# A change to a kernel

A Trainium2 kernel in raw Bass. Each change is traced through the code before it is run; then its result is given, and at the end why.

## The inputs

From the reference program:

~~~python
D_MODEL = 1024
BATCH = 1
SEQ = 256
DEPTH = 2
N_EVEN = (DEPTH + 1) // 2
N_ODD = DEPTH // 2
EPS = 1e-6
GDN_HEADS = D_MODEL // 256
GDN_DK = 128
GDN_DV = 128
GDN_CONV = 4
GDN_CHUNK = 64
SB_HEADS = D_MODEL // 128
SB_DH = 64
SB_BLOCK = 128
RET_HEADS = D_MODEL // 256
RET_DK = 256
RET_DV = 512
RET_CHUNK = 128
ROPE_BASE = 10000.0
FFN_HIDDEN = ((8 * D_MODEL // 3 + 255) // 256) * 256
GDN_QK = GDN_HEADS * GDN_DK
GDN_VW = GDN_HEADS * GDN_DV
SB_W = SB_HEADS * SB_DH
HYB_SPLITS = (GDN_QK, GDN_QK, GDN_VW, GDN_VW, GDN_HEADS, GDN_HEADS, SB_W, SB_W, SB_W)
HYB_IN = sum(HYB_SPLITS)
CONV_CH = 2 * GDN_QK + GDN_VW
MIX_W = GDN_VW + SB_W
RET_QK = RET_HEADS * RET_DK
RET_VW = RET_HEADS * RET_DV
RET_SPLITS = (RET_QK, RET_QK, RET_VW, RET_VW)
RET_IN = sum(RET_SPLITS)
MIX_WIDTH = D_MODEL
LRU_WIDTH = MIX_WIDTH // 2
LRU_BLOCKS = 8
LRU_BLOCK_DIM = LRU_WIDTH // LRU_BLOCKS
CONV_WIDTH = 4
LRU_C = 8.0
N_HEADS = 8
HEAD_DIM = (MIX_WIDTH - LRU_WIDTH) // N_HEADS
def setup_inputs(seed=0):
    out = dict(first_inputs(seed))
    for name, value in second_inputs(seed + 1).items():
        if name != "x":
            out[name + "_2"] = value
    return out
def setup_inputs(seed=0):
    import zlib
    import numpy as np
    out = dict(_drawn_inputs(seed))
    spreads = {}
    factors = {'sb_q_norm': 4.908,
     'sb_k_norm': 5.047,
     'lru_ba_2': 24.877,
     'lru_bx_2': 8.0,
     'cmp_pos_k_2': 33.556,
     'cmpk_b1_2': 50.342,
     'cmpk_b2_2': 64.0,
     'cmp_pos_v_2': 4.536,
     'cmpv_b1_2': 6.725,
     'cmpv_b2_2': 4.46,
     'gn_lru_g_2': 5.456,
     'gn_nsa_g_2': 5.116}
    for name, (base, spread) in spreads.items():
        noise = np.random.default_rng([zlib.crc32(name.encode()), seed]).standard_normal(out[name].shape)
        drawn = base * np.exp(spread * noise) if base else spread * noise
        out[name] = __import__('jax').numpy.asarray(drawn.astype(out[name].dtype))
    for name, factor in factors.items():
        out[name] = (out[name] * factor).astype(out[name].dtype)
    return out
~~~

## The kernel

This version passes the check below. Parts that the changes do not touch are left out, as marked.

~~~python
from contextlib import ExitStack
import numpy as np
import concourse.bass as bass
from concourse import mybir
F32 = mybir.dt.float32
F32R = mybir.dt.float32r
U32 = mybir.dt.uint32
ALU = mybir.AluOpType
AF = mybir.ActivationFunctionType
AX = mybir.AxisListType
P = 128
T = 256
D = 1024
KD = D // P
# ... lines 15 to 23 left out
NEXP = 128
# ... lines 25 to 29 left out
def _place(table, items):
    at = 0
# ... lines 32 to 52 left out
        self.handle, self.value, self.at, self.known = handle, 0, {}, False
    def up(self, name=None):
        self.value += 1
        if name is not None:
            self.mark(name)
        return self.handle, 1
# ... lines 59 to 61 left out
        self.at[name] = self.value
# ... lines 63 to 72 left out
    def then_inc(self, *a):
        return self
# ... lines 75 to 117 left out
    def get(self, n, shape=None):
        for s in self.spans:
            if s[1] - s[0] >= n:
                v = self.buf[:, s[0]:s[0] + n]
                s[0] += n
                if shape:
                    names = "abcd"[:len(shape)]
                    v = v.rearrange(f"p ({' '.join(names)}) -> p {' '.join(names)}", **dict(zip(names, shape)))
                return v
        raise MemoryError(f"{n} words: {self.spans}")
# ... lines 128 to 132 left out
def bc(v, shape):
    return v.to_broadcast(list(shape))
def quarter(i):
    return slice(i * 128, (i + 1) * 128)
def heads4(v):
    return v.rearrange("p (h t) -> p h t", h=4)
def program(nc, dr, out):
# ... lines 140 to 142 left out
    at = [nc.sbuf_base + (-nc.sbuf_base) % 32]
    def place(name, words, dt=F32, offset=None):
        if offset is None:
            offset = at[0]
            at[0] += 4 * words + (-4 * words) % 32
        return nc.alloc_sbuf_tensor_at(name, [P, words], dt, offset=offset)[:, :]
    o_g = at[0]
    gmem = place("gmem", 32768)
    hid = place("hid_r", 2 * FM * 256, F32R, o_g).rearrange("p (s k t) -> p s k t", s=2, k=FM)
    oT = place("ot_r", 2 * 16 * 256, F32R, o_g).rearrange("p (s k t) -> p s k t", s=2, k=16)
    alr = place("al_r", 3200, F32R, o_g)
    o_cr = at[0]
    cr = place("cr", 1024, F32R)
    crf = place("crf", 1024, F32, o_cr)
# ... lines 157 to 166 stand in the diff
    xs = nc.dram_tensor("xs", [P, 2048], F32, kind="Internal").ap()
    gs = nc.dram_tensor("gs", [NEXP, P, 256], F32, kind="Internal").ap()
# ... lines 169 to 175 stand in the diff
        return PS[:, i, :] if k == 1 else PS[:, i:i + k, :]
    def top(i):
        return gmem[:, 32768 - 1024 * (i + 1):32768 - 1024 * i]
    def col(name, i=0, n=1):
# ... lines 180 to 226 left out
    X = Trio("main", sem)
    N = Trio("norm", sem)
    C = Trio("conv", sem)
    G = Trio("gdn", sem)
    K = Trio("stick", sem)
# ... lines 232 to 234 left out
    L = Trio("lru", sem)
    Q = Trio("route", sem)
    Z = Trio("spread", sem)
# ... lines 238 to 243 left out
    cmp_in, lru_in, att_in, ln1_in, sub_in, ln2_in, xs_out = (
        [sem(f"{n}{l}") for l in range(2)] for n in ("cmp_in", "lru_in", "att_in", "ln1_in", "sub_in", "ln2_in", "xs_out"))
    zeroed, kin_made = Signal(sem("zeroed")), Signal(sem("kin_made"))
    spilled = [sem(f"spilled{i}") for i in range(8)]
    back_in = [sem(f"back_in{i}") for i in range(8)]
    out_sem = sem("out_sem")
    M = Room(gmem, [(0, 32768 - 4096)])
# ... lines 251 to 280 left out
    M = Room(gmem, [(2 * FM * 256, 32768 - 10240)])
# ... lines 282 to 285 left out
    M = Room(gmem, [(0, 32768 - 10240)])
# ... lines 287 to 304 left out
    M = Room(gmem, [(0, 32768)])
# ... lines 306 to 337 left out
    my = gmem[:, 32768 - 2048:32768].rearrange("p (a n) -> p a n", a=2)
    l1g, l1b = crf, ohm
    M = Room(gmem, [(16384, 32768)])
# ... lines 341 to 365 stand in the diff
        return br, a, h0, nh, 128 * (a + 1), st + 1 == len(BANKS) or BANKS[st + 1][0:2] != (br, a)
    def order(s):
        bg = Weave()
# ... lines 369 to 521 left out
    def tensor_program(pe):
# ... lines 523 to 528 left out
        def mm(o, pairs, first=True, final=True, skip=False):
            for i, (a, b) in enumerate(pairs):
                ins = pe.matmul(o, a, b, start=first and i == 0, stop=final and i == len(pairs) - 1,
                                skip_group_check=skip)
            return ins
# ... lines 534 to 543 left out
        def col_unit(o, src):
            j, hi, lo = next_unit()
            hi, lo = (v.rearrange("p (k n) -> p k n", k=KD) for v in (hi, lo))
            mm3(o, [(hi[:, k, :], lo[:, k, :], src[:, 0, k, :], src[:, 1, k, :])
                    for k in range(KD)]).then_inc(*W.pe.up(j))
        def row_unit(banks, src, i, of, n, kn, ku):
            j, hi, lo = next_unit()
            hi, lo = (v.rearrange("p (k n) -> p k n", k=kn) for v in (hi, lo))
# ... lines 552 to 557 left out
        def out_unit(b, src, k, k0, of):
            j, hi, lo = next_unit()
# ... lines 560 to 572 left out
        def modulate(m, q):
            j, hi, lo = next_unit()
# ... lines 575 to 1007 left out
        def mix_out_a(l, n, i):
            if i == 0:
                claim(0, 1)
            pe.wait_ge(*L.dve["lo", l])
# ... lines 1012 to 1014 left out
        def lru_norm(l):
# ... lines 1016 to 1019 left out
            ins.then_inc(*L.pe.up(("ss", l)))
            drained[2] = L.dve["ss", l]
        def mix_sum_a(l, n):
            pass
        def nsa_turn(l, a):
# ... lines 1025 to 1028 left out
            drained[b] = N.dve[("on", l), "lo", a, 1]
        def mix_out(l, k):
            if k == 4:
                claim(2, 3, 4, 5)
                pe.wait_ge(*N.dve[("on", l), "lo", 0, 1])
# ... lines 1034 to 1036 left out
        def layer_norm(tag, src, g, b_, split):
            if split:
                for a in range(2):
                    pe.wait_ge(*N.dve[tag, "x", a])
                    for g_n in range(2):
# ... lines 1042 to 1044 left out
                        drained[b] = N.dve[tag, "lo", a, g_n]
        def peer_start(l):
            pe.wait_ge(*N.dve[("l1", l), "lo", 1, 1])
# ... lines 1048 to 1053 left out
        def peer_scores(l):
            pe.wait_ge(sub_in[l], 32)
            pe.wait_ge(*X.act["pq", l, 7])
            for a in range(2):
                for c4 in range(4):
                    b = 4 + c4
                    claim(b)
                    for j in range(4):
                        i = 4 * c4 + j
                        ins = mm(bank(b)[:, quarter(j)], [(pqT[:, i, quarter(a)], skT[:, i % 2, :])])
                    ins.then_inc(*X.pe.up(("ps", l, a, c4)))
                    drained[b] = X.act["ps", l, a, c4]
        def router(l, a):
# ... lines 1067 to 1069 left out
            pe.wait_ge(*Q.dve["slot", l, a])
            for j in range(3):
                ins = pe.transpose(bank(6)[:, quarter(j)], slot[:, j, :], ident)
            ins.then_inc(*Q.pe.up(("slot", l, a)))
            drained[6] = Q.dve["keep", l, a]
            yield
        def spread(l, a):
            pe.wait_ge(*Q.dve["keep", l, a])
            for i in range(33):
                if i < 32:
                    yield
                if i:
                    g = (i - 1) % 2
                    claim(4 + g)
# ... lines 1084 to 1090 stand in the diff
                        yield
        def peer_u(l, e):
            claim(e % 4)
            col_unit(bank(e % 4)[:, 0:256], xr)
            drained[e % 4] = X.act["gelu", l, e]
        def peer_turn(l):
            claim(0, 1, 2, 3)
        def peer_v(l, e):
            pe.wait_ge(*X.dve["c", l, e])
            c = e % 2
            j, hi, lo = next_unit()
            for a in range(2):
                for n in range(2):
                    v = slice(n * 512, (n + 1) * 512)
                    ins = mm3(bank(2 * a + n), [(ccr[:, c, 0, quarter(a)], ccr[:, c, 1, quarter(a)], hi[:, v], lo[:, v])],
# ... lines 1106 to 1124 left out
    def scalar_program(act):
        n_split = [0]
        def f(o, a, func, **k):
            return act.activation(o, a, func, **k)
        def split():
# ... lines 1130 to 1136 left out
            hi = halves_of(j)[0]
            *first, (a, b, c) = parts_of(j)
            for a_, b_, c_ in first:
                f(hi[:, a_:b_], raws[j % NRAW][:, a_:b_], AF.Identity, scale=c_)
            if c is None:
                f(hi[:, a:b], raws[j % NRAW][:, a:b], AF.Copy).then_inc(*W.act.up(j))
            else:
                f(hi[:, a:b], raws[j % NRAW][:, a:b], AF.Identity, scale=c).then_inc(*W.act.up(j))
        def done():
            return W.pe[n_split[0] - 3]
        def root(T_, name, v):
            act.wait_ge(*T_.dve[name, "var"])
            f(v, v, AF.Sqrt).then_inc(*T_.act.up((name, "root")))
        def softplus(T_, name, v, tmp):
# ... lines 1151 to 1153 left out
            f(a, a, AF.Exp, scale=-1.0).then_inc(*T_.act.up((name, "exp")))
            act.wait_ge(*T_.dve[name, "w"])
            f(q, w, AF.Ln).then_inc(*T_.act.up((name, "ln")))
        def hi_of(tag, dst, a, g, b):
            act.wait_ge(*N.pe[tag, "t", a, g])
            f(dst[:, 0, 4 * g:4 * g + 4, quarter(a)], bank(b).rearrange("p (k t) -> p k t", k=4),
              AF.Copy).then_inc(*N.act.up((tag, "hi", a, g)))
        def prologue():
            act.wait_ge(start_in, 48)
            f(cact, col("c", 0, 8), AF.Silu).then_inc(*X.act.up("cact"))
            act.wait_ge(*X.act.now)
            f(ch, cact, AF.Copy).then_inc(*X.act.up("ch"))
            split()
            split()
            softplus(L, "lam", lam8, lamt)
        def modulate(m, q):
            split()
        def ada_norm(tag):
            h = norms[tag][0]
            ss = small_v[:, 0:2]
# ... lines 1174 to 1176 left out
            for a in range(2):
                f(h[:, a, :], x[:, a, :], AF.Square, accum_out=ss[:, a:a + 1]).then_inc(*N.act.up((tag, "sq", a)))
            root(N, tag, ss)
# ... lines 1180 to 1209 left out
        def gdn():
            for i in range(4):
# ... lines 1212 to 1215 left out
                f(gsq[i].rearrange("p h t -> p (h t)"), qkv[c][:, 2 * j:2 * j + 2, :].rearrange("p a t -> p (a t)"),
                  AF.Square).then_inc(*G.act.up(("sq", i)))
                yield
                yield
                act.wait_ge(*G.dve["eps", i])
# ... lines 1221 to 1227 stand in the diff
            f(beta3, gab[:, :, 4:8], AF.Sigmoid).then_inc(*G.act.up("beta"))
            act.wait_ge(*G.dve["ekd"])
            f(ekd, ekd, AF.Exp).then_inc(*G.act.up("ekd"))
# ... lines 1231 to 1257 left out
                act.wait_ge(*G.pe["o", a])
                f(oab[:, a, 0:512], bank(5 + a), AF.Copy).then_inc(*G.act.up(("o", a)))
            yield
# ... lines 1261 to 1267 stand in the diff
            for lv in range(7):
                yield
                yield
# ... lines 1271 to 1277 left out
        def stick():
            sq, sk, _ = sqkv
            tmp = sk_aT.rearrange("p h t -> p (h t)")[:, 0:1024].rearrange("p (a n) -> p a n", a=2)
            for c in range(2):
                act.wait_ge(*X.act["sqkv", c, 1])
# ... lines 1283 to 1289 stand in the diff
                f(dst[:, :, 128:256], bank(3).rearrange("p (k t) -> p k t", k=4), AF.Copy).then_inc(*K.act.up(("t", c, 1)))
            yield
            for g0 in range(0, 8, 2):
                z = PS[:, 2:4, 0:384]
                act.wait_ge(*K.pe["z", g0])
                if g0:
                    act.wait_ge(*K.dve["sp", g0 - 2])
                f(sk_ta, z, AF.Abs).then_inc(*K.act.up())
                act.wait_ge(*K.act.now)
                f(sk_ta, sk_ta, AF.Exp, scale=-1.0).then_inc(*K.act.up())
                act.wait_ge(*K.act.now)
                f(sk_ta, sk_ta, AF.Ln, bias=1.0).then_inc(*K.act.up(("ln", g0)))
# ... lines 1302 to 1326 left out
        def ffn_in(l, m, i):
            split()
            if i:
                b = m % 3
                s_ = sg[:, m % 4, :]
# ... lines 1332 to 1334 left out
                f(s_, bank(b)[:, 0:256], AF.Silu).then_inc(*X.act.up(("silu", l, m)))
                act.wait_ge(*X.dve["gu", l, m])
                f(hid[:, 0, m, :], s_, AF.Copy).then_inc(*X.act.up(("hid", l, m)))
# ... lines 1338 to 1351 left out
        def ret_products():
            ss = small_v[:, 0:8]
            for hh in range(4):
                for a in range(2):
# ... lines 1356 to 1359 left out
                    f(rob[a][:, e], bank(b), AF.Square,
                      accum_out=ss[:, 4 * a + hh:4 * a + hh + 1]).then_inc(*R.act.up(("sq", hh, a)))
# ... lines 1362 to 1382 left out
        def mix_col(l, i):
# ... lines 1384 to 1389 left out
            for j in range(i - 3 if i == 15 else i - 1, i + 1):
                c = MIX_COLS[j]
                src = bank(j // 2 % 2)[:, 256 * (j % 2):256 * (j % 2) + 256]
                bias = col(f"bin{l}", c)
# ... lines 1394 to 1397 left out
                elif c < 12:
                    f(nqT[:, c - 8, :], src, AF.Identity, bias=qb8[:, 4 * l + c - 8:4 * l + c - 7],
                      scale=0.125).then_inc(*X.act.up(("col", l, j)))
# ... lines 1401 to 1406 left out
        def cmp_hidden(l):
            act.wait_ge(*S.pe["h", l, 1])
            for i in range(2):
# ... lines 1410 to 1412 left out
                else:
                    act.wait_ge(*zeroed[l, "hv"])
                    f(hv4[:, :, :, 0:15], bc(h.unsqueeze(2), [64, 2, 4, 15]), AF.Gelu_apprx_tanh,
                      bias=col(f"b1v{l}")[0:64]).then_inc(*S.act.up(("h", l, 1)))
# ... lines 1417 to 1421 left out
        def lru_decay(l):
            for j, (dst, bias) in enumerate(((ra, "ba"), (ri, "bx"))):
                act.wait_ge(*L.pe["r", l, j])
                for m in range(4):
                    f(dst[:, m, :], PS[:, 4 + 2 * j + m // 2, 256 * (m % 2):256 * (m % 2) + 256], AF.Sigmoid,
                      bias=col(f"{bias}{l}", m)).then_inc(*L.act.up(("r", l, j) if m == 3 else None))
# ... lines 1428 to 1440 left out
        def lru_y(l):
            act.wait_ge(*L.dve["y", l])
            f(xr[:, 0, 0:4, :], gl, AF.Copy).then_inc(*L.act.up(("hi", l)))
            f(ra, gl, AF.Square).then_inc(*L.act.up(("sq", l)))
# ... lines 1445 to 1457 left out
        def att_exp(l, st):
# ... lines 1459 to 1464 left out
            for i in range(nh):
                hh = h0 + i
                f(dst[:, i, :], src[:, i, :], AF.Exp, bias=nmx[:, br, a, hh:hh + 1],
# ... lines 1468 to 1480 left out
        def nsa_turn(l, a):
            act.wait_ge(*S.dve["sum", l, a])
            if a == 0:
                act.wait_ge(*S.act["ss", l, 1])
            f(nscr, onsa[:, a, :], AF.Square, accum_out=rn[:, 2 + a:3 + a]).then_inc(*S.act.up(("ss", l, a)))
            hi_of(("on", l), xr, a, 1, 4 - a)
            if a == 0:
                root(S, ("on", l), rn[:, 2:4])
        def mix_out(l, k):
            split()
        def layer_norm(tag, src, g, b_, split_):
            root(N, tag, small_v[:, 24:28].rearrange("p (a s) -> p a s", s=2)[:, :, 1])
# ... lines 1493 to 1510 left out
        def router(l, a):
# ... lines 1512 to 1514 left out
            gt = slot[:, 2, :].rearrange("p (h k) -> p h k", h=8)
# ... lines 1516 to 1519 left out
        def spread(l, a):
            act.wait_ge(*Q.dve["keep", l, a])
            for i in range(33):
                if i < 32:
                    g = i % 2
                    if i > 1:
                        act.wait_ge(*Z.pe[l, a, i - 2])
                    elif a:
# ... lines 1528 to 1536 stand in the diff
                    yield
        late = []
# ... lines 1539 to 1545 stand in the diff
                spill(l)
# ... lines 1547 to 1555 stand in the diff
            halve(l, 0)
        def halve(l, e):
            act.wait_ge(*X.dve["w", l, e])
            if e >= 2:
                act.wait_ge(*W.pe[base_v[l] + e - 2])
            f(ccr[:, e % 2, 0, :], gel[e % 8], AF.Copy).then_inc(*X.act.up(("c", l, e)))
# ... lines 1562 to 1581 left out
    def vector_program(dve):
        n_split = [0]
        def ts(o, a, s1, s2, op0, op1=None):
            if op1 is None:
                return dve.tensor_scalar(o, a, s1, None, op0)
            return dve.tensor_scalar(o, a, s1, s2, op0, op1)
        def tt(o, a, b, op):
            return dve.tensor_tensor(o, a, b, op)
        def stt(o, a, s, b, op0, op1):
            return dve.scalar_tensor_tensor(out=o, in0=a, scalar=s, in1=b, op0=op0, op1=op1)
        def own(T_):
            dve.wait_ge(*T_.dve.now)
        def split():
# ... lines 1595 to 1598 left out
            hi, lo = halves_of(j)
            dve.wait_ge(*W.act[j])
            *first, (a, b, c) = parts_of(j)
            for a_, b_, c_ in first:
                stt(lo[:, a_:b_], raws[j % NRAW][:, a_:b_], c_, hi[:, a_:b_].bitcast(F32), ALU.mult, ALU.subtract)
            if c is None:
                tt(lo[:, a:b], raws[j % NRAW][:, a:b], hi[:, a:b].bitcast(F32), ALU.subtract).then_inc(*W.dve.up(j))
            else:
                stt(lo[:, a:b], raws[j % NRAW][:, a:b], c, hi[:, a:b].bitcast(F32), ALU.mult,
                    ALU.subtract).then_inc(*W.dve.up(j))
        def done():
            return W.pe[n_split[0] - 3]
        def zero(v, shape=None):
            o = ones[:, 0:1]
            for _ in range(len(shape or ()) - 2):
                o = o.unsqueeze(2)
            return ts(v, bc(o, shape or [v.shape[0], v.shape[1]]), 0.0, None, ALU.mult)
        def root(T_, name, v, scale, eps):
            own(T_)
            ts(v, v, scale, eps, ALU.mult, ALU.add).then_inc(*T_.dve.up((name, "var")))
            dve.wait_ge(*T_.act[name, "root"])
            dve.reciprocal(v, v).then_inc(*T_.dve.up((name, "rstd")))
        def newton(T_, name, y, v, t):
            own(T_)
            dve.tensor_single_scalar(t.bitcast(U32), v.bitcast(U32), 1, ALU.logical_shift_right).then_inc(*T_.dve.up())
            own(T_)
            ts(y.bitcast(U32), t.bitcast(U32), -1.0, float(0x5f3759df), ALU.mult, ALU.add).then_inc(*T_.dve.up())
            for i in range(3):
# ... lines 1627 to 1629 left out
                stt(t, t, -0.5, v, ALU.mult, ALU.mult).then_inc(*T_.dve.up())
                own(T_)
                stt(y, t, 1.5, y, ALU.add, ALU.mult).then_inc(*T_.dve.up(name if i == 2 else None))
        def softplus(T_, name, v, tmp):
# ... lines 1634 to 1636 left out
            stt(a, v, -1.0, v, ALU.mult, ALU.max).then_inc(*T_.dve.up((name, "abs")))
            dve.wait_ge(*T_.act[name, "exp"])
            ts(w, a, 1.0, None, ALU.add).then_inc(*T_.dve.up((name, "w")))
            dve.wait_ge(*T_.act[name, "ln"])
            ts(w, w, -1.0, None, ALU.add).then_inc(*T_.dve.up())
# ... lines 1642 to 1660 left out
        def prologue():
# ... lines 1662 to 1668 left out
            for l in range(2):
                ts(lam8[:, 4 * l:4 * l + 4], col(f"lam{l}", 0, 4), -1.0, None, ALU.mult).then_inc(*L.dve.up())
                ts(qb8[:, 4 * l:4 * l + 4], col(f"bin{l}", 8, 4), 0.125, None, ALU.mult).then_inc(*L.dve.up())
            softplus(L, "lam", lam8, lamt)
            own(L)
            ts(lam8, lam8, -8.0, None, ALU.mult).then_inc(*L.dve.up("lam"))
        def modulate(m, q):
# ... lines 1676 to 1684 left out
            if m == 3 and q == 3:
                own(X)
                stt(hy_aa, hy_aa, 1.0, hy_nm, ALU.add, ALU.mult).then_inc(*X.dve.up())
        def ada_norm(tag):
            h, sh, aa = norms[tag]
            ss = small_v[:, 0:2]
# ... lines 1691 to 1703 left out
            root(N, tag, ss, 1.0 / D, EPS) if tag != "hyb" else root_first(tag, ss)
            for a in range(2):
                own(N)
                stt(h[:, a, :], x[:, a, :], ss[:, a:a + 1], aa, ALU.mult, ALU.mult).then_inc(*N.dve.up())
# ... lines 1708 to 1712 left out
        def root_first(name, v):
            ts(v, v, 1.0 / D, EPS, ALU.mult, ALU.add).then_inc(*N.dve.up((name, "var")))
            dve.wait_ge(*N.act[name, "root"])
# ... lines 1716 to 1718 left out
        def conv(c):
            dve.wait_ge(*X.act["qkv", 2 * c + 1])
            own(C)
            for m in range(4):
                d = qkv[c][:, m, :]
                for j in range(4):
                    wc = col("hconv", j * 12 + c * 4 + m)
                    s = hy_cb[c][:, m, j:j + 256]
                    if j == 0:
                        ts(d, s, wc, None, ALU.mult).then_inc(*C.dve.up())
                    else:
                        own(C)
                        stt(d, s, wc, d, ALU.mult, ALU.add).then_inc(*C.dve.up(("cv", c) if m == j == 3 else None))
# ... lines 1732 to 1741 left out
        def gdn():
            q_, k_, v_ = qkv
            for i in range(4):
# ... lines 1745 to 1750 left out
                ts(tmp, bank(4 + i), EPS, None, ALU.add).then_inc(*G.dve.up(("eps", i)))
                dve.wait_ge(*G.act["root", i])
                dve.reciprocal(tmp, tmp).then_inc(*G.dve.up())
                own(G)
                stt(v, v, f, tmp, ALU.mult, ALU.mult).then_inc(*G.dve.up("unit qk" if i == 3 else None))
            dve.wait_ge(hyb_in, 112)
# ... lines 1757 to 1763 stand in the diff
            dve.wait_ge(*G.pe["cum"])
            dve.tensor_copy(gcs, bank(4)[:, 0:8]).then_inc(*G.dve.up())
            dve.tensor_copy(gtot, bank(4)[:, 8:16]).then_inc(*G.dve.up("gtot"))
            own(G)
            tt(ekd, gtot, gcs, ALU.subtract).then_inc(*G.dve.up("ekd"))
# ... lines 1769 to 1771 left out
            for a in range(2):
                yield
                dve.wait_ge(*G.pe["tok", a, 1])
                tt(vb[a], heads4(bank(6)), bc(beta3[:, a, :].unsqueeze(2), [P, 4, 128]),
# ... lines 1776 to 1779 left out
            tt(kbe, ktok[1], bc(be3[:, 1, :].unsqueeze(2), [P, 4, 128]), ALU.mult).then_inc(*G.dve.up())
            tt(kdec, ktok[0], bc(ekd3[:, 0, :].unsqueeze(2), [P, 4, 128]), ALU.mult).then_inc(*G.dve.up())
            for a in range(2):
                dve.wait_ge(*G.pe["gr", a])
                gr = heads4(bank(7))
                for hh in range(4):
                    i = a * 4 + hh
                    stt(ET[a][:, hh, :], gr[:, hh, :], gcs[:, i:i + 1], maskneg, ALU.subtract,
# ... lines 1788 to 1810 left out
            yield
            dve.wait_ge(*G.pe["ws"])
            dve.wait_ge(*G.act["u", 1])
# ... lines 1814 to 1820 stand in the diff
            root(G, "o", ss, 1.0 / 128, EPS)
            for a in range(2):
                o4 = oab[:, a, 0:512].rearrange("p (h e) -> p h e", h=4)
                own(G)
                tt(o4, o4, bc(ss[:, 4 * a:4 * a + 4].unsqueeze(2), [P, 4, 128]), ALU.mult).then_inc(*G.dve.up())
                own(G)
                tt(o4, o4, bc(gdnn.unsqueeze(1), [P, 4, 128]), ALU.mult).then_inc(*G.dve.up())
# ... lines 1828 to 1831 left out
        def levels(a):
            idb = bc(ident.unsqueeze(1), [P, 4, 128])
            b1, b2 = 4 + 2 * a, 5 + 2 * a
            for lv in range(7):
                mask = bc(con[:, 4 + lv, :].unsqueeze(1), [P, 4, 128])
# ... lines 1837 to 1840 left out
                if lv == 0:
                    dve.wait_ge(*G.pe["X", a, 0])
                    tt(Dm[a], idb, heads4(bank(b1)), ALU.subtract).then_inc(*G.dve.up(("Dm", a, 0)))
                    tt(DT[a], idb, NT[a], ALU.subtract).then_inc(*G.dve.up(("DT", a, 0)))
# ... lines 1845 to 1848 left out
                if lv < 6:
                    tt(Dm[a], Dm[a], heads4(bank(b1)), ALU.subtract).then_inc(*G.dve.up(("Dm", a, lv)))
                tt(DT[a], DT[a], heads4(bank(b2)), ALU.subtract).then_inc(*G.dve.up(("DT", a, lv)))
                yield
# ... lines 1853 to 1859 stand in the diff
                                  ALU.add).then_inc(*K.dve.up(("ss", c)))
            root(K, "rs", ss, 1.0 / 64, EPS)
            for c, g in ((0, sbq), (1, sbk)):
                v = sqkv[c].rearrange("p a (h e) -> p (a h) e", e=64)
                own(K)
                tt(v, v, bc(ss[:, 16 * c:16 * c + 16].unsqueeze(2), [P, 16, 64]), ALU.mult).then_inc(*K.dve.up())
                own(K)
                tt(v, v, bc(g.unsqueeze(1), [P, 16, 64]), ALU.mult).then_inc(*K.dve.up())
            sqv = sq.rearrange("p a n -> p (a n)")
            own(K)
            ts(sqv, sqv, 0.125, None, ALU.mult).then_inc(*K.dve.up("qk"))
# ... lines 1871 to 1875 left out
            mk = bc(sbmask.unsqueeze(1), [P, 2, 128])
            z = PS[:, 2:4, 0:384]
            for g0 in range(0, 8, 2):
                yield
                dve.wait_ge(*K.act["ln", g0])
                stt(sk_sp, z, 0.0, sk_ta, ALU.max, ALU.add).then_inc(*K.dve.up())
                dg = sk_sp.rearrange("p h (c t) -> p h c t", c=3)
                own(K)
                for c in (0, 2):
                    tt(dg[:, :, c, :], dg[:, :, c, :], mk, ALU.mult).then_inc(*K.dve.up(("sp", g0) if c else None))
# ... lines 1886 to 1889 left out
                ts(av_, z, 0.0, None, ALU.min).then_inc(*K.dve.up(("min", g0)))
# ... lines 1891 to 1897 left out
        def hybrid_turn():
# ... lines 1899 to 1903 left out
            stt(top(2), top(2), 1.0, nf0, ALU.add, ALU.mult).then_inc(*X.dve.up())
        def residual(name, gt, tmp, p_done):
            dve.wait_ge(*p_done)
            for a in range(2):
                for n in range(2):
                    e = slice(512 * n, 512 * n + 512)
# ... lines 1910 to 1913 left out
                    key = (name, i) if isinstance(name, str) else (*name, i)
                    tt(x[:, a, e], x[:, a, e], tmp[:, a, e], ALU.add).then_inc(*X.dve.up(key))
# ... lines 1916 to 1919 left out
        def mods(part):
# ... lines 1921 to 1923 left out
            for n in range(6 * part, 6 * part + 6):
                i = n % 2
                for q in range(4):
# ... lines 1927 to 1933 left out
                    for k in range(2):
                        if q + k:
                            own(A)
                        stt(acc[:, i, :], slot_[:, k * 512:(k + 1) * 512], cact[:, 2 * q + k:2 * q + k + 1],
                            own_b[:, i, :] if q + k == 0 else acc[:, i, :], ALU.mult,
                            ALU.add).then_inc(*A.dve.up(("aux", u) if k else ("bias", n) if q == 0 else None))
# ... lines 1940 to 1947 left out
        def ffn_in(l, m, i):
            split()
            if i:
                b = m % 3
                s_ = sg[:, m % 4, :]
# ... lines 1953 to 2002 left out
        def ret_turn():
            ss = small_v[:, 0:8]
# ... lines 2005 to 2151 left out
        def mix_sum_a(l, n):
# ... lines 2153 to 2155 left out
            for a in range(2):
                v = my[:, a, 512 * n:512 * n + 512]
                stt(v, bank(a), rn[:, a:a + 1], v, ALU.mult, ALU.add).then_inc(*X.dve.up(("out a", l, n, a)))
        def nsa_turn(l, a):
            lo_of(("on", l), xr, a, 1, 4 - a)
            if a == 0:
                dve.wait_ge(*S.act["ss", l, 0])
                root(S, ("on", l), rn[:, 2:4], 1.0 / 512, LN_EPS)
        def mix_out(l, k):
            split()
            if k == 7:
                dve.wait_ge(*done())
                dve.wait_ge(*S.dve[("on", l), "rstd"])
                for i in range(4):
                    a = i // 2
                    v = my[:, a, 512 * (i % 2):512 * (i % 2) + 512]
                    stt(v, bank(2 + i), rn[:, 2 + a:3 + a], v, ALU.mult, ALU.add).then_inc(*X.dve.up(("mix out", l, i)))
        def layer_norm(tag, src, g, b_, split_):
            st = small_v[:, 0:24].rearrange("p (a s) -> p a s", a=2)
            mv = small_v[:, 24:28]
# ... lines 2176 to 2186 left out
            root(N, tag, mv.rearrange("p (a s) -> p a s", s=2)[:, :, 1], 1.0, LN_EPS)
            own(N)
            for a in range(2):
                stt(x[:, a, :], src[:, a, :], mv[:, 2 * a:2 * a + 1], g, ALU.subtract, ALU.mult).then_inc(*N.dve.up())
                own(N)
                stt(x[:, a, :], x[:, a, :], mv[:, 2 * a + 1:2 * a + 2], b_, ALU.mult,
# ... lines 2193 to 2203 left out
        def top16(l, rows):
            for i in range(0, len(rows), 2):
                pair = rows[i:i + 2]
                at_ = [Q.dve.now, Q.dve.now]
                for step in range(5):
                    if step == 3:
                        yield
                    for r, (vals, v16, i16_) in enumerate(pair):
# ... lines 2212 to 2214 left out
                        elif step in (1, 4):
# ... lines 2216 to 2222 left out
        def router(l, a):
            s = sc2[a]
            if a == 0:
                dve.wait_ge(sub_in[l], 32)
                ts(rsm, i16, 0.0, None, ALU.mult).then_inc(*Q.dve.up())
            dve.wait_ge(*X.act["ps", l, 1, 3])
            yield from top16(l, [(s[:, i, :], sv[:, i, :], siu[:, i, :]) for i in range(16)])
# ... lines 2230 to 2248 stand in the diff
                own(Q)
                dve.tensor_copy(fl, src).then_inc(*Q.dve.up())
                own(Q)
                for g in range(2):
                    r = slice(64 * g, 64 * g + 64)
                    tt(big[:, r, :], bc(fl[:, r].unsqueeze(2), [P, 64, 16]), bc(i16.unsqueeze(1), [P, 64, 16]),
                       ALU.is_equal).then_inc(*Q.dve.up())
                    yield
                own(Q)
                for g in range(2):
                    bh = big[:, 64 * g:64 * g + 64, :].rearrange("p (h s) k -> p h s k", h=4)
                    tt(bh, bh, bc(f3[:, 4 * g:4 * g + 4, c, :].unsqueeze(2), [P, 4, 16, 16]),
# ... lines 2261 to 2263 left out
                for g in range(2):
                    r = slice(64 * g, 64 * g + 64)
                    dve.tensor_reduce(slot[:, c, r], big[:, r, :], AX.X, ALU.add).then_inc(*Q.dve.up())
                    yield
            gt = slot[:, 2, :].rearrange("p (h k) -> p h k", h=8)
            own(Q)
            tt(gt, cv, bc(cv[:, :, 0:1], [P, 8, 16]), ALU.subtract).then_inc(*Q.dve.up(("cv", l, a)))
# ... lines 2271 to 2275 left out
            own(Q)
            tt(gt, gt, bc(rsm[:, 8:16].unsqueeze(2), [P, 8, 16]), ALU.mult).then_inc(*Q.dve.up())
            own(Q)
# ... lines 2279 to 2286 stand in the diff
            for i in range(33):
                if i < 32:
                    g = i % 2
                    if i > 1:
# ... lines 2291 to 2300 stand in the diff
                    dve.wait_ge(*Z.pe[l, a, i - 1])
                    dve.tensor_copy(gmat[:, t4:t4 + 4, :], bank(4 + (i - 1) % 2).rearrange(
                        "p (t e) -> p t e", t=4)).then_inc(*Z.dve.up(("g", l, a, i - 1)))
# ... lines 2304 to 2307 left out
        def weigh(l, e):
            dve.wait_ge(back_in[e % 8], 16 * (16 * l + e // 8 + 1))
            if e == 0:
                own(Z)
            tt(gel[e % 8], gel[e % 8], gmat[:, :, e], ALU.mult).then_inc(*X.dve.up(("w", l, e)))
        def halve(l, e):
            dve.wait_ge(*X.act["c", l, e])
            tt(ccr[:, e % 2, 1, :], gel[e % 8], ccr[:, e % 2, 0, :].bitcast(F32),
               ALU.subtract).then_inc(*X.dve.up(("c", l, e)))
# ... lines 2317 to 2326 left out
        def peer_end(l):
            dve.wait_ge(*done())
            dve.wait_ge(ln2_in[l], 48)
            for i in range(4):
                a, e = i // 2, slice(512 * (i % 2), 512 * (i % 2) + 512)
                stt(x[:, a, e], xo[:, a, e], ALPHA, bank(i), ALU.mult, ALU.add).then_inc(*X.dve.up(("y", l, i)))
# ... lines 2333 to 2346 left out
    def sync_program(sp):
        n_load = [0]
        def load():
# ... lines 2350 to 2353 left out
            if j >= NRAW:
                sp.wait_ge(*W.dve[j - NRAW])
            src, n = units[j]
            sp.dma_start(raws[j % NRAW][:, 0:n], src).then_inc(raw_in[j % NRAW], 16)
        def reload(l, e):
            if e >= NEXP:
                return
# ... lines 2361 to 2366 stand in the diff
        for j in range(NRAW):
            load()
        for j in range(NU):
            for l in range(2):
                if j == base_v[l] - NEXP - 16:
                    sp.wait_ge(*N.dve[("l1", l), "x", 1])
                    sp.dma_start(xs, xmem).then_inc(xs_out[l], 16)
# ... lines 2374 to 2379 left out
        sp.wait_ge(*N.dve[("l2", 1), "x", 1])
        sp.dma_start(out.rearrange("(a p) n -> p a n", p=P), x).then_inc(out_sem, 16)
        sp.wait_ge(out_sem, 16)
    def pool_program(pool):
# ... lines 2384 to 2399 left out
        def aux(part):
            load(top(5 if part == 0 else 8), row("nm1" if part == 0 else "nf1"), nm1_in)
            for n in range(6 * part, 6 * part + 6):
                if n - 6 * part >= 2:
                    pool.wait_ge(*A.dve["bias", n - 2])
# ... lines 2405 to 2407 left out
                load(bias_of[part][0:1, n % 2, :], dr["rows"][o:o + 512].unsqueeze(0), bias_in[n % 2])
# ... lines 2409 to 2497 left out
    put("iota", np.tile(i, (P, 1)))
# ... lines 2499 to 2639 left out
~~~

## The check

Each version is built for the chip and then run in the instruction-level simulator with its race detector on. The run must end, and the outputs must be finite and agree with the reference within bounds. A version can fail by a data race, a semaphore race, a deadlock, NaN or inf, wrong values, a read of memory that it has not written, or a refusal by the build. The simulator fills memory that was never written with NaN and refuses most reads of bytes that still belong to an earlier tile.

## Change 1, to the kernel above

~~~diff
--- before.py
+++ after.py
@@ -157,10 +157,15 @@
     o_xr = at[0]
     xr = place("xr", 4096, F32R).rearrange("p (s k t) -> p s k t", s=2, k=KD)
     xrf = place("xrf", 4096, F32, o_xr)
-    xmem = place("xmem", 2048)
+    o_x = at[0]
+    xmem, ohr1 = place("xmem", 2048), place("oh_r1", 1024, F32R, o_x + 4096)
     wr = place("wr", NSPLIT * 2048, F32R).rearrange("p (i s n) -> p i s n", i=NSPLIT, s=2)
     cst0, cols = place("cst0", 512), place("cols", N_COL)
-    small_v, keepm, ohm = place("small", 336), place("keep", 768), place("oh", 1024)
+    small_v = place("small", 144)
+    o_keep = at[0]
+    keepm, keepr = place("keep", 1024), place("keep_r", 1024, F32R, o_keep)
+    o_oh = at[0]
+    ohm, ohr0 = place("oh", 1024), place("oh_r0", 1024, F32R, o_oh)
     rawm = place("raw", NRAW * UNIT)
     assert at[0] <= nc.sbuf_usable_end, (at[0], nc.sbuf_usable_end)
     PS = ctx.enter_context(nc.psum_tensor("psum", [P, 8, 512], F32))
@@ -169,7 +174,7 @@
     x = xmem.rearrange("p (a n) -> p a n", a=2)
     raws = [rawm[:, i * UNIT:(i + 1) * UNIT] for i in range(NRAW)]
     ident, ones, iota, tri = (cst0[:, quarter(i)] for i in range(4))
-    cact = small_v[:, 320:328]
+    cact = small_v[:, 132:140]
     ch, cl = cr[:, 0:8], cr[:, 8:16]
     gmat = gmem.rearrange("p (t e) -> p t e", t=T)
     def bank(i, k=1):
@@ -341,25 +346,28 @@
     skT, i16 = M.get(256, (2, 128)), M.get(16)
     pqT = gmem[:, 0:4096].rearrange("p (i t) -> p i t", i=16)
     sc2 = [M.get(2048, (16, 128)) for _ in range(2)]
-    keep = keepm.rearrange("p (j t) -> p j t", j=3)
+    keep = keepm.rearrange("p (j t) -> p j t", j=4)
+    gate_hi = keepr[:, 512:768]
     sv, si, sif = M.get(256, (16, 16)), M.get(256, (16, 16)), M.get(256, (16, 16))
-    cand = M.get(2048, (8, 256))
+    cand = M.get(640, (8, 80))
     cv, ci = M.get(128, (8, 16)), M.get(256)
     slot = M.get(384, (3, 128))
     big = M.get(2048, (128, 16))
     rsm = M.get(16)
     siu = si.bitcast(U32)
     cu3 = ci[:, 0:128].bitcast(U32).rearrange("p (h k) -> p h k", h=8)
-    oh = ohm.rearrange("p (i j n) -> p i j n", i=2, j=4)
-    oha = crf.rearrange("p (i j n) -> p i j n", i=2, j=4)
+    oh = [v.rearrange("p (j s n) -> p j s n", j=4, s=2) for v in (ohr0, ohr1)]
+    oha = cr.rearrange("p (i j n) -> p i j n", i=2, j=4)
+    ohaf = crf.rearrange("p (i j n) -> p i j n", i=2, j=4)
     gel = [xmem[:, i * 256:(i + 1) * 256] for i in range(8)]
+    NGEL = 4
     xo = xrf[:, 0:2048].rearrange("p (a n) -> p a n", a=2)
     l2g, l2b = xrf[:, 2048:3072], ohm
     ccr = cr.rearrange("p (i s t) -> p i s t", i=2, s=2)
     def head(hh):
         return slice(64 * (hh // 4), 64 * (hh // 4) + 64), hh % 4
-    lam8, lamt, qb8 = small_v[:, 200:208], small_v[:, 208:240], small_v[:, 240:248]
-    rn, rt = small_v[:, 248:252], small_v[:, 252:256]
+    lam8, lamt, qb8 = small_v[:, 76:84], small_v[:, 84:116], small_v[:, 116:124]
+    rn, rt = small_v[:, 124:128], small_v[:, 128:132]
     BANKS = [(br, a, h0, 4 - 2 * a) for br, a in ((0, 1), (1, 1), (0, 0), (1, 0)) for h0 in range(0, 8, 4 - 2 * a)]
     def bank_of(st):
         br, a, h0, nh = BANKS[st]
@@ -1084,7 +1092,7 @@
                     pe.wait_ge(*Z.dve["oh", l, a, i - 1])
                     pe.wait_ge(*Z.act["oh", l, a, i - 1])
                     for j in range(4):
-                        ins = mm(bank(4 + g)[:, quarter(j)], [(oh[:, g, j, :], oha[:, g, j, :])])
+                        ins = mm(bank(4 + g)[:, quarter(j)], [(oh[g][:, j, s_, :], oha[:, g, j, :]) for s_ in range(2)])
                     ins.then_inc(*Z.pe.up((l, a, i - 1)))
                     drained[4 + g] = Z.dve["g", l, a, i - 1]
                     if i < 32:
@@ -1221,7 +1229,7 @@
                 tmp = gsq[i].rearrange("p h t -> p (h t)")
                 f(tmp, tmp, AF.Sqrt).then_inc(*G.act.up(("root", i)))
             softplus(G, "dt", g_, small_v[:, 0:32])
-            nea = small_v[:, 40:44]
+            nea = small_v[:, 32:36]
             act.wait_ge(hyb_in, 112)
             f(nea, alog, AF.Exp).then_inc(*G.act.up("nea"))
             act.wait_ge(*X.dve["gab"])
@@ -1261,7 +1269,7 @@
             for a in range(2):
                 act.wait_ge(*G.act["o", a])
                 f(ET[a], oab[:, a, 0:512].rearrange("p (h e) -> p h e", h=4), AF.Square).then_inc(*G.act.up(("osq", a)))
-            root(G, "o", small_v[:, 100:108])
+            root(G, "o", small_v[:, 36:44])
             for a in range(2):
                 yield
         def levels(a):
@@ -1283,7 +1291,7 @@
                 if c:
                     act.wait_ge(*K.dve["ss", 0])
                 f(tmp, sqkv[c], AF.Square).then_inc(*K.act.up(("sq", c)))
-            root(K, "rs", small_v[:, 128:160])
+            root(K, "rs", small_v[:, 44:76])
             yield
             for c, dst in enumerate((sk_qT, sk_kT)):
                 act.wait_ge(*K.pe["t", c, 1])
@@ -1528,9 +1536,9 @@
                         act.wait_ge(*Z.pe[l, 0, 30 + i])
                     for j in range(4):
                         tk = 128 * a + 4 * i + j
-                        f(oha[:, g, j, :], iota, AF.Square, bias=keep[:, 0, tk:tk + 1]).then_inc(*Z.act.up())
+                        f(ohaf[:, g, j, :], iota, AF.Square, bias=keep[:, 0, tk:tk + 1]).then_inc(*Z.act.up())
                     act.wait_ge(*Z.act.now)
-                    f(oha[:, g, :, :], oha[:, g, :, :], AF.Relu, scale=-1.0,
+                    f(oha[:, g, :, :], ohaf[:, g, :, :], AF.Relu, scale=-1.0,
                       bias=1.0).then_inc(*Z.act.up(("oh", l, a, i)))
                     yield
                 if 0 < i < 32:
@@ -1539,7 +1547,7 @@
         def spill(l):
             e = late.pop()
             act.wait_ge(*X.act["gelu", l, e])
-            act.dma_start(gs[e], gel[e % 8]).then_inc(spilled[e % 8], 16)
+            act.dma_start(gs[e], gel[e % NGEL]).then_inc(spilled[e % 8], 16)
         def peer_u(l, e):
             split()
             if late:
@@ -1547,9 +1555,9 @@
             act.wait_ge(*done())
             if e == 0:
                 act.wait_ge(xs_out[l], 16)
-            if e >= 8:
-                act.wait_ge(spilled[e % 8], 16 * (16 * l + e // 8))
-            f(gel[e % 8], bank(e % 4)[:, 0:256], AF.Gelu_apprx_tanh).then_inc(*X.act.up(("gelu", l, e)))
+            if e >= NGEL:
+                act.wait_ge(spilled[(e - NGEL) % 8], 16 * (16 * l + (e - NGEL) // 8 + 1))
+            f(gel[e % NGEL], bank(e % 4)[:, 0:256], AF.Gelu_apprx_tanh).then_inc(*X.act.up(("gelu", l, e)))
             late.append(e)
         def peer_turn(l):
             spill(l)
@@ -1757,7 +1765,7 @@
             own(X)
             tt(g3, gab[:, :, 0:4], bc(dtb.unsqueeze(1), [P, 2, 4]), ALU.add).then_inc(*G.dve.up())
             softplus(G, "dt", g_, small_v[:, 0:32])
-            nea = small_v[:, 40:44]
+            nea = small_v[:, 32:36]
             dve.wait_ge(*G.act["nea"])
             own(G)
             stt(g3, g3, -1.0, bc(nea.unsqueeze(1), [P, 2, 4]), ALU.mult, ALU.mult).then_inc(*G.dve.up("g"))
@@ -1814,7 +1822,7 @@
             tt(vnew[1], vnew[1], heads4(bank(4)), ALU.subtract).then_inc(*G.dve.up("vnew"))
             yield
             yield
-            ss = small_v[:, 100:108]
+            ss = small_v[:, 36:44]
             for a in range(2):
                 dve.wait_ge(*G.act["osq", a])
                 dve.tensor_reduce(ss[:, 4 * a:4 * a + 4], ET[a], AX.X, ALU.add).then_inc(*G.dve.up())
@@ -1853,7 +1861,7 @@
         def stick():
             sq, sk, _ = sqkv
             tmp = sk_aT.rearrange("p h t -> p (h t)")[:, 0:1024].rearrange("p (a n) -> p a n", a=2)
-            ss = small_v[:, 128:160]
+            ss = small_v[:, 44:76]
             for c in range(2):
                 dve.wait_ge(*K.act["sq", c])
                 dve.tensor_reduce(ss[:, 16 * c:16 * c + 16], tmp.rearrange("p a (h e) -> p (a h) e", e=64), AX.X,
@@ -2230,19 +2238,29 @@
             own(Q)
             dve.tensor_copy(sif, siu).then_inc(*Q.dve.up())
             s4 = sv.rearrange("p (h c) k -> p h c k", c=2)
-            for g in range(2):
-                r = slice(4 * g, 4 * g + 4)
-                tt(cand[:, r, :].rearrange("p h (a b) -> p h a b", a=16), bc(s4[:, r, 0, :].unsqueeze(3), [P, 4, 16, 16]),
-                   bc(s4[:, r, 1, :].unsqueeze(2), [P, 4, 16, 16]), ALU.add).then_inc(*Q.dve.up())
-                yield
+            tt(cand[:, :, 0:16], bc(s4[:, :, 0, 0:1], [P, 8, 16]), s4[:, :, 1, :], ALU.add).then_inc(*Q.dve.up())
+            tt(cand[:, :, 16:72].rearrange("p h (a b) -> p h a b", a=7), bc(s4[:, :, 0, 1:8].unsqueeze(3), [P, 8, 7, 8]),
+               bc(s4[:, :, 1, 0:8].unsqueeze(2), [P, 8, 7, 8]), ALU.add).then_inc(*Q.dve.up())
+            yield
+            tt(cand[:, :, 72:80], s4[:, :, 0, 8:16], bc(s4[:, :, 1, 0:1], [P, 8, 8]), ALU.add).then_inc(*Q.dve.up())
+            yield
             own(Q)
             yield from top16(l, [(cand[:, hh, :], cv[:, hh, :], cu3[:, hh, :]) for hh in range(8)])
             cf = ci[:, 0:128].bitcast(U32)
             hi = ci[:, 128:256].bitcast(U32)
+            past, ix, jx = slot[:, 0, :], slot[:, 1, :], slot[:, 2, :]
             own(Q)
-            dve.tensor_single_scalar(hi, cf, 4, ALU.logical_shift_right).then_inc(*Q.dve.up())
+            ts(hi, cf, -8.0, 0.0, ALU.add, ALU.max).then_inc(*Q.dve.up())
+            ts(past, cf, -72.0, 0.0, ALU.add, ALU.max).then_inc(*Q.dve.up())
             own(Q)
-            dve.tensor_single_scalar(cf, cf, 15, ALU.bitwise_and).then_inc(*Q.dve.up())
+            dve.tensor_single_scalar(hi, hi, 3, ALU.logical_shift_right).then_inc(*Q.dve.up())
+            own(Q)
+            stt(ix, hi, 1.0, hi, ALU.min, ALU.add).then_inc(*Q.dve.up())
+            own(Q)
+            stt(jx, ix, -8.0, cf, ALU.mult, ALU.add).then_inc(*Q.dve.up())
+            tt(hi, hi, past, ALU.add).then_inc(*Q.dve.up())
+            own(Q)
+            tt(cf, jx, past, ALU.subtract).then_inc(*Q.dve.up())
             f3 = sif.rearrange("p (h c) k -> p h c k", c=2)
             for c, src in ((0, hi), (1, cf)):
                 fl = slot[:, 2, :]
@@ -2279,8 +2297,12 @@
             ts(slot[:, 0, :], slot[:, 0, :], -1.0, None, ALU.mult).then_inc(*Q.dve.up(("slot", l, a)))
             yield
             dve.wait_ge(*Q.pe["slot", l, a])
-            dve.tensor_copy(keep[:, :, a * 128:(a + 1) * 128],
-                            bank(6)[:, 0:384].rearrange("p (j t) -> p j t", j=3)).then_inc(*Q.dve.up(("keep", l, a)))
+            dve.tensor_copy(keep[:, 0:2, quarter(a)],
+                            bank(6)[:, 0:256].rearrange("p (j t) -> p j t", j=2)).then_inc(*Q.dve.up())
+            dve.tensor_copy(gate_hi[:, quarter(a)], bank(6)[:, 256:384]).then_inc(*Q.dve.up())
+            own(Q)
+            tt(keep[:, 3, quarter(a)], bank(6)[:, 256:384], gate_hi[:, quarter(a)].bitcast(F32),
+               ALU.subtract).then_inc(*Q.dve.up(("keep", l, a)))
             yield
         def spread(l, a):
             dve.wait_ge(*Q.dve["keep", l, a])
@@ -2291,10 +2313,16 @@
                         dve.wait_ge(*Z.pe[l, a, i - 2])
                     elif a:
                         dve.wait_ge(*Z.pe[l, 0, 30 + i])
-                    for j in range(4):
-                        tk = 128 * a + 4 * i + j
-                        ts(oh[:, g, j, :], iota, keep[:, 1, tk:tk + 1], keep[:, 2, tk:tk + 1], ALU.is_equal,
-                           ALU.mult).then_inc(*Z.dve.up(("oh", l, a, i) if j == 3 else None))
+                    elif g:
+                        dve.wait_ge(xs_out[l], 16)
+                    tk = slice(128 * a + 4 * i, 128 * a + 4 * i + 4)
+                    key, g_hi, g_lo = (bc(keep[:, j, tk].unsqueeze(2), [P, 4, 128]) for j in (1, 2, 3))
+                    hi, lo = oh[g][:, :, 0, :], oh[g][:, :, 1, :]
+                    tt(lo, bc(iota.unsqueeze(1), [P, 4, 128]), key, ALU.is_equal).then_inc(*Z.dve.up())
+                    own(Z)
+                    tt(hi, lo.bitcast(F32), g_hi, ALU.mult).then_inc(*Z.dve.up())
+                    own(Z)
+                    tt(lo, lo.bitcast(F32), g_lo, ALU.mult).then_inc(*Z.dve.up(("oh", l, a, i)))
                     yield
                 if i:
                     t4 = 128 * a + 4 * (i - 1)
@@ -2361,6 +2389,7 @@
             if e == 0:
                 for k in range(8):
                     sp.wait_ge(spilled[k], 16 * (16 * l + 16))
+                sp.wait_ge(*Z.dve["g", l, 1, 31])
             if e >= 8:
                 sp.wait_ge(*X.dve["c", l, e - 8])
             sp.dma_start(gel[e % 8], gs[e]).then_inc(back_in[e % 8], 16)
~~~

### Trace

1. The diff, hunk by hunk.
- Placement: `ohr1` (F32R, 1024 words) aliases `xmem` at byte `o_x + 4096`. `small_v` shrinks from 336 to 144 words, `keepm` grows from 768 to 1024 with alias `keepr`, and `ohm` gains alias `ohr0`.
- `cact` moves to `small_v[:, 132:140]`.
- `keep` gets 4 rows, `gate_hi = keepr[:, 512:768]`, `cand` becomes 8×80, `oh` becomes a list of two [4, 2, 128] buffers, `oha` is F32R with `ohaf` as its F32 alias, `NGEL = 4`, and `lam8`, `lamt`, `qb8`, `rn`, `rt` move.
- PE `spread`: two matmuls per quarter of banks 4 and 5.
- ACT and DVE `gdn` and `stick`: `nea` to 32:36, `"o"` to 36:44, `"rs"` to 44:76.
- ACT `spread`: Square into `ohaf`, Relu into `oha`.
- ACT `spill` and `peer_u`: `gel[e % 4]`, a new wait on `spilled`.
- DVE `router`: 80 candidates, new index decode, `keep` written in three parts.
- DVE `spread`: a wait on `xs_out`, three `tt` with two `own(Z)`.
- SP `reload`: an added wait on `Z.dve["g", l, 1, 31]`.

2. Space. `small` goes from 1344 to 576 bytes (−768) and `keep` from 3072 to 4096 (+1024), a net +256 bytes. The total cannot be formed, because `N_COL`, `NSPLIT`, `NRAW` and `UNIT` are left out. The shrinking of `small` suggests the margin is narrow.

3. Does `small_v` overlap anew? The ranges are 0:32 (scratch, unchanged), 32:36, 36:44, 44:76, 76:84, 84:116, 116:124, 124:128, 128:132 and 132:140. All are disjoint and end below 144. ACT and DVE name the same range for `nea`, `"o"` and `"rs"`.

4. Does the candidate set hold the top 16? A pair of ranks (i, j) from two sorted lists can reach the top 16 only if (i+1)(j+1) ≤ 16. For i=0 that is j 0..15 (columns 0:16). For i=1..7 it is j ≤ 7 (columns 16:72, 7×8 = 56). For i=8..15 it is j=0 (columns 72:80). All 80 columns are written before `own(Q)` and `top16`. The sorting steps of `top16` are left out.

5. Decode by hand, with h = max(cf−8, 0)>>3, past = max(cf−72, 0), ix = min(h, 1)+h, jx = cf−8·ix, and results h+past and jx−past.
- cf=5: h=0, ix=0, result (0, 5).
- cf=15: h=7>>3=0, result (0, 15).
- cf=16: h=1, ix=2, jx=0, result (1, 0).
- cf=71: h=7, ix=8, jx=7, result (7, 7).
- cf=72: h=8, ix=9, jx=0, past=0, result (8, 0).
- cf=79: h=8, past=7, jx=7, result (15, 0).
Each matches the layout of step 4. The values are small integers, and the Trainium skill, "VectorE: DVE Perf Modes", states that integer operands are converted to fp32 and are exact below 2^24.

6. Same-engine order in the decode. The same page warns that consecutive DVE instructions need a semaphore for a read after a write. Every such read follows an `own(Q)`. One pair has no wait: `stt(jx, ix, -8.0, cf, ...)` and `tt(hi, hi, past, ...)` read `ix`, `cf` and `hi`, `past`, and write `jx` and `hi`, so they share nothing. `tt(cf, jx, past)` overwrites `cf` after `own(Q)`. For a=1 the early writes to `slot` follow `dve.wait_ge(*Q.pe["slot", l, a])` of a=0, so the transposes have read it.

7. `keep`. Rows 0:2 and `gate_hi` (row 2) are copied, then `own(Q)`, then row 3 = PSUM − hi. That instruction takes one PSUM input. The mark `"keep"` sits on the last of the three, which is behind the wait for the first two, so `drained[6]` covers all reads of bank 6. Row 2 is written under `keep_r` and read under `keep` as `g_hi`. Both names cover the same bytes, as `cr` and `crf` do, and the writer precedes the mark that DVE `spread` waits on.

8. `oh[1]` against `gel`. `ohr1` starts at word 1024 of `xmem` and so covers `gel[4..7]`. ACT now writes only `gel[0..3]` during `peer_u`. Has `x` left before `oh[1]` is first written at a=0, i=1? `dve.wait_ge(xs_out[l], 16)` closes the DMA read, and the last PE use of the l1 transposes precedes the router chain. At i=0, g=0, `oh[0]` aliases `ohm`, as `oh` did before. Later trips wait `Z.pe[l, a, i - 2]`, or `Z.pe[l, 0, 30 + i]` for a=1 and i=0, 1, which has the same parity.

9. Can a reload hit `oh[1]` while PE reads it? `reload(l, 0)` waits `Z.dve["g", l, 1, 31]`, which follows `Z.pe[l, 1, 31]`, the last reader (g=1). Reloads for e=4..7 are issued later on SP. A cycle would need the spread to wait on a load behind that wait. The weave order is left out; `weigh(l, 0)` already needs a finished `gmat`, so the spread ends before the first reload is consumed.

10. Spill waits. `spilled[k]` rises by 16 per spill, 16 spills per layer. For l=0: e=4 waits `spilled[0] ≥ 16` (spill 0); e=11 waits `spilled[7] ≥ 16` (spill 7); e=12 waits `spilled[0] ≥ 32` (spill 8); e=127 waits `spilled[3] ≥ 16·16 = 256` (spill 123, the 16th). For l=1, e=4 waits 272. The next increment of that semaphore is spill e+4, issued after this wait, so one DMA per semaphore is in flight. The final value 256 agrees with `16 * (16 * l + 16)` in `reload`. `gs[e]` is indexed as before, and the reload into `gel[e % 8]` is independent of the spill slot.

11. PE accumulation. Each quarter j gets `start` on s_=0 and accumulates on s_=1 before quarter j+1 starts. The Trainium skill, "PSUM — Partial Sum Buffer", states that a later start clears bits and not data, and that matmuls complete in program order. Finished quarters survive. `lo` first holds the 0/1 mask, `hi` = mask·g_hi, then `lo` = mask·g_lo behind `own(Z)`; the sum restores the gate.

12. F32R operands. Both matmul operands are now F32R. `oh` is last written by DVE through F32R views, and `oha` by the Relu through `cr`. The Square writes the same bytes as plain F32 under `crf` first, and `act.wait_ge(*Z.act.now)` orders the Relu read. Whether the build objects to an earlier unrounded writer of those bytes, the Trainium skill does not say. The mark `Z.dve["oh"]` is on the last `tt`, behind both waits.

13. Weighing. No step leads to a fault that the printed lines make certain. The riskiest new access is the DVE write of `oh[1]` over `xmem[:, 1024:2048]`, closed at its start by `dve.wait_ge(xs_out[l], 16)` and at its end by `sp.wait_ge(*Z.dve["g", l, 1, 31])`. The open risks are a refusal at build, from the extra 256 bytes or the mixed F32, U32 and F32R operands, and after it an alias access in the omitted weave. The forecast is a pass.

Verdict before the run: it passes the check (chance of passing: 62 in 100).

### Result

The version read memory that it had not written, or went out of bounds.

~~~text
RuntimeError: Attempt to read data for sbuf tensor keep_63 (id: 20) accessed memory that's potentially conflicting with
  - keep_r_64 (line 148, 
~~~

## Trying a fix

Step 7 of the trace named the access but took it as harmless. The message refuses a read made as `keep_63` (id 20) of bytes that conflict with `keep_r_64`; its line 148 belongs to `keep_r_64`, and its list is cut there. In the DVE `router`, `gate_hi`, which is `keepr[:, 512:768]`, is filled under `keep_r`. Words 512 to 767 are also row 2 of `keep`. In the DVE `spread`, the change reads `keep[:, j, tk]` for j in (1, 2, 3), so j=2 fetches the rounded half under the other tensor's name. The subtraction that makes row 3 already reads `gate_hi[:, quarter(a)].bitcast(F32)`, under the writer's name. The repair must do the same for `g_hi`; rows 1 and 3 are written and read as `keep`. The printed pairs `ohaf` to `oha` and `lo.bitcast(F32)` read under their writer's name and need no mending.

~~~diff
--- before.py
+++ after.py
@@ -2317,5 +2317,6 @@
                         dve.wait_ge(xs_out[l], 16)
                     tk = slice(128 * a + 4 * i, 128 * a + 4 * i + 4)
-                    key, g_hi, g_lo = (bc(keep[:, j, tk].unsqueeze(2), [P, 4, 128]) for j in (1, 2, 3))
+                    key, g_lo = (bc(keep[:, j, tk].unsqueeze(2), [P, 4, 128]) for j in (1, 3))
+                    g_hi = bc(gate_hi[:, tk].bitcast(F32).unsqueeze(2), [P, 4, 128])
                     hi, lo = oh[g][:, :, 0, :], oh[g][:, :, 1, :]
                     tt(lo, bc(iota.unsqueeze(1), [P, 4, 128]), key, ALU.is_equal).then_inc(*Z.dve.up())
~~~

`gate_hi[:, tk].bitcast(F32)` covers the same four words per partition as before, now under `keep_r`, which wrote them, so the refused read is gone. Shape, values, waits and space stay as they were. The run had not got past this read, so a second fault may show later: `oh[1]` over `xmem`, the doubled matmuls, or the new spill slots. Each looked ordered in the printed lines, which favours a pass. Chance of passing: 80 in 100.

The patched version passed the check.

The run confirms that reading `g_hi` through `gate_hi` ends the refusal, and the version passes in the simulator; it was not run on a chip. The patch quiets the check while the program does the same as before: same words, dtype, values and waits. It gives up no overlap and no part of the change. No other printed read needs the same mend. The new spill slots and the doubled matmuls passed with the rest, and no run tested either alone.

## Why change 1 failed

The deciding rule comes from the message and the description of the check: most reads under one tensor's name of bytes last written under another tensor placed at the same address are refused, whatever semaphores order them, and this DVE read was. The kernel before the change wrote all of its three rows under `keep` and read them under `keep`, so no second name was involved.

By the printed code only the checker objects. `dve.wait_ge(*Q.dve["keep", l, a])` already ordered the write before the read, so the same bytes would be read on a chip (not run).

The trace in hindsight. Step 7 stood on the fault and dismissed it: "Both names cover the same bytes, as `cr` and `crf` do". It tested order and assumed that a shared address makes the names interchangeable, without looking for a writer of words 512:768 under `keep`; the printed `router` has none.

The analogy was false. Printed F32 reads of F32R-written data go through the writer's tensor, as in `hi[:, a:b].bitcast(F32)` and `ccr[:, e % 2, 0, :].bitcast(F32)`. In ACT `spread`, Square writes `ohaf` before Relu reads `ohaf`, and Relu writes `oha` before PE reads `oha`.

Step 13 therefore claimed wrongly that no printed line makes a fault certain, ranked `oh[1]` as riskiest and placed the alias risk in omitted lines. The pass of the patched version also settles the build doubts of steps 2, 12 and 13: the extra 256 bytes fit, and the F32 writer of the same bytes under `crf`, beside the F32R writers of `cr`, is accepted.

Step 6 counted one pair without a wait in the decode, but `ts(hi, cf, ...)` and `ts(past, cf, ...)` are a second such pair; both only read `cf` and write different words, so the miss is harmless. The counts of steps 3, 4, 5 and 10 recount correctly.

To carry over. When a change places a second SBUF tensor at the address of another, such as an F32R alias, check for each read that the last write of those bytes used the same tensor; a semaphore between them does not satisfy the simulator, while a `bitcast` of the writer's view does.
